# A change to a kernel

A Trainium2 kernel in raw Bass. Each change is traced through the code before it is run; then its result is given, and at the end why.

## The inputs

From the reference program:

~~~python
D_MODEL = 1024
BATCH = 1
SEQ = 1024
DEPTH = 1
DEC_BATCH = 1
DEC_SEQ = 64
PAST_LEN = 512
CHUNK = 64
QBLOCK = 128
EPS = 1e-6
MLA_HEADS = 8
Q_LORA = 256
KV_LORA = 128
NOPE_DIM = 64
ROPE_DIM = 32
V_DIM = 64
QK_DIM = NOPE_DIM + ROPE_DIM
ATT_WIDTH = MLA_HEADS * V_DIM
ROPE_BASE = 10000.0
GM_HEADS = 8
GM_HEAD_DIM = 64
GM_WIDTH = GM_HEADS * GM_HEAD_DIM
GM_CHUNK = 128
MIX_WIDTH = ATT_WIDTH + GM_WIDTH
IN_COLS = Q_LORA + KV_LORA + ROPE_DIM + 2 * GM_WIDTH
N_GROUPS = 4
EXPERTS_PER_GROUP = 8
N_EXPERTS = N_GROUPS * EXPERTS_PER_GROUP
TOP_K = 2
D_EXPERT = 256
MOE_BLOCK = 128
kernel_name = "hymba_mla_gmlp_hmoe_stream_step"
_drawn_inputs = setup_inputs
def setup_inputs(seed: int = 0) -> dict:
    key = jax.random.key(seed)
    ks = iter(jax.random.split(key, 40))
    def nrm(shape, scale):
        return jax.random.normal(next(ks), shape, jnp.float32) * scale
    def gain(shape):
        return 1.0 + nrm(shape, 0.02)
    L, D = DEPTH, D_MODEL
    return {
        "x_prompt": nrm((BATCH, SEQ, D), 1.0),
        "x_sample": nrm((DEC_BATCH, DEC_SEQ, D), 1.0),
        "cache_ckv": nrm((L, DEC_BATCH, PAST_LEN, KV_LORA), 1.0),
        "cache_krope": nrm((L, DEC_BATCH, PAST_LEN, ROPE_DIM), 1.0),
        "c_prompt": nrm((BATCH, D), 1.0),
        "c_sample": nrm((DEC_BATCH, D), 1.0),
        "w_ada": nrm((L, D, 6 * D), 0.3 * D ** -0.5),
        "b_ada": nrm((L, 6 * D), 0.01),
        "g_norm_mix": gain((L, D)),
        "w_in": nrm((L, D, IN_COLS), D ** -0.5),
        "g_q_lat": gain((L, Q_LORA)),
        "w_uq": nrm((L, Q_LORA, MLA_HEADS * QK_DIM), Q_LORA ** -0.5),
        "g_kv_lat": gain((L, KV_LORA)),
        "w_ukv": nrm((L, KV_LORA, MLA_HEADS * (NOPE_DIM + V_DIM)), KV_LORA ** -0.5),
        "g_qnorm": gain((L, QK_DIM)),
        "g_knorm": gain((L, QK_DIM)),
        "g_ln_v": gain((L, GM_WIDTH)),
        "b_ln_v": nrm((L, GM_WIDTH), 0.02),
        "w_spatial": nrm((L, GM_HEADS, GM_CHUNK, GM_CHUNK), GM_CHUNK ** -0.5),
        "b_spatial": gain((L, GM_HEADS, GM_CHUNK)),
        "g_out_attn": gain((L, ATT_WIDTH)),
        "g_out_gmlp": gain((L, GM_WIDTH)),
        "w_out": nrm((L, MIX_WIDTH, D), MIX_WIDTH ** -0.5),
        "g_norm_ffn": gain((L, D)),
        "w_router_group": nrm((L, D, N_GROUPS), D ** -0.5),
        "b_router_group": nrm((L, N_GROUPS), 0.01),
        "w_router_expert": nrm((L, D, N_EXPERTS), D ** -0.5),
        "b_router_expert": nrm((L, N_EXPERTS), 0.01),
        "w_gate_e": nrm((L, N_EXPERTS, D, D_EXPERT), D ** -0.5),
        "w_up_e": nrm((L, N_EXPERTS, D, D_EXPERT), D ** -0.5),
        "w_down_e": nrm((L, N_EXPERTS, D_EXPERT, D), D_EXPERT ** -0.5),
    }
def setup_inputs(seed=0):
    import zlib
    import numpy as np
    out = dict(_drawn_inputs(seed))
    spreads = {}
    factors = {'b_ada': 3.529,
     'g_q_lat': 8.0,
     'g_kv_lat': 7.297,
     'g_qnorm': 8.0,
     'g_knorm': 8.0,
     'g_ln_v': 2.8,
     'b_ln_v': 2.97,
     'b_spatial': 8.0,
     'g_out_attn': 8.0,
     'g_out_gmlp': 8.0,
     'g_norm_ffn': 8.0,
     'b_router_group': 8.0,
     'b_router_expert': 8.0}
    for name, (base, spread) in spreads.items():
        noise = np.random.default_rng([zlib.crc32(name.encode()), seed]).standard_normal(out[name].shape)
        drawn = base * np.exp(spread * noise) if base else spread * noise
        out[name] = __import__('jax').numpy.asarray(drawn.astype(out[name].dtype))
    for name, factor in factors.items():
        out[name] = (out[name] * factor).astype(out[name].dtype)
    return out
~~~

## The kernel

This version passes the check below. Parts that the changes do not touch are left out, as marked.

~~~python
from contextlib import ExitStack
import numpy as np
import concourse.bass as bass
from concourse import mybir
F32 = mybir.dt.float32
BF16 = mybir.dt.bfloat16
I32 = mybir.dt.int32
U32 = mybir.dt.uint32
ALU = mybir.AluOpType
ACT = mybir.ActivationFunctionType
AXX = mybir.AxisListType.X
P = 128
D = 1024
KD = D // P
NT = 8
# ... lines 16 to 24 left out
GW = 512
# ... lines 26 to 34 left out
ADA_COLS = 256
ADA_CHUNKS = 6 * D // ADA_COLS
# ... lines 37 to 43 left out
        self.sem, self.n = sem, 0
# ... lines 45 to 48 left out
    def __call__(self, ins, signal=None):
# ... lines 50 to 53 left out
class Banks:
# ... lines 55 to 64 left out
    def claim(self, pe, tag):
        b, _, before = self.at[tag]
# ... lines 67 to 71 left out
    def read(self, eng, tag):
        b, use, _ = self.at[tag]
# ... lines 74 to 93 left out
def build_in(nc, a, o, ctx):
    def sem(name):
        return nc.alloc_semaphore(name)
    cursor = [(nc.sbuf_base + 63) // 64 * 64]
    def sb(name, shape, dt=F32):
        n = int(np.prod(shape[1:])) * (2 if dt == BF16 else 4)
        t = nc.alloc_sbuf_tensor_at(name, list(shape), dt, offset=cursor[0])
        cursor[0] += (n + 31) // 32 * 32
        assert cursor[0] <= nc.sbuf_usable_end, (name, cursor[0])
        return t
# ... lines 104 to 112 left out
    gm_d = nc.dram_tensor("gmlp_scratch", (TOK, GW), F32).ap()
# ... lines 114 to 130 left out
    ones = sb("ones", [P, P])
# ... lines 132 to 135 left out
    W_in = sb("W_in", [P, KD, LAT + 2 * GW])
    W_out = sb("W_out", [P, KD, D])
    keep_out = cursor[0]
    W_uq = sb("W_uq", [P, 2, H * QK])
    W_ukv = sb("W_ukv", [P, H * (ND + VD)])
    c_in = sb("c_in", [P, 2, KD])
    c_act = sb("c_act", [P, KD, 2])
    A1 = sb("A1", [P, KD, 2])
    ada_w = sb("ada_w", [P, 3, KD, ADA_COLS])
    ada_row = sb("ada_row", [2, 2, ADA_COLS])
    xbuf = sb("xbuf", [P, 2, D])
    xn = sb("xn", [P, D])
    hT = sb("hT", [P, 2, KD, P])
    lat = sb("lat", [P, 2, LAT])
    latn = sb("latn", [P, QL + KVL])
    latT = sb("latT", [P, 3, P])
    u_sb = sb("u_sb", [P, 2, GW])
    gv = sb("gv", [P, GW])
    vrows = sb("vrows", [P, GW])
    qh = sb("qh", [P, H, QK])
    kh = sb("kh", [P, 2, H, QK])
# ... lines 157 to 163 stand in the diff
    sq_q = sb("sq_q", [P, H, QK])
    sq_k = sb("sq_k", [P, H, ND])
    rot = sb("rot", [P, H, RD])
    rot2 = sb("rot2", [P, H, RD])
    krot = sb("krot", [P, RD])
    ctmp = sb("ctmp", [P, RD])
    wsp = sb("wsp", [P, H, P])
    wspT = sb("wspT", [P, H, P])
    ln_g = sb("ln_g", [P, GW])
    ln_b = sb("ln_b", [P, GW])
    rope_q = sb("rope_q", [P, NT, 2 * RD])
    rope_k = sb("rope_k", [P, NT, 2 * RD])
    grope = sb("grope", [P, 2, 2 * RD])
    cck = sb("cck", [P, NC_, KVL + RD])
    st = sb("st", [P, 64])
    cursor[0] = keep_out
    kT = sb("kT", [QK, H, SEQ])
    vall = sb("vall", [P, NT, H * VD])
    qbuf = sb("qbuf", [P, 2, H, QK])
# ... lines 183 to 187 left out
    attn = sb("attn", [P, GW])
# ... lines 189 to 197 left out
    junk_v2 = sb("junk_v2", [P, GW])
# ... lines 199 to 249 left out
    s_ada = [sem(f"ada_chunk_loaded{i}") for i in range(3)]
    s_cache = sem("cache_loaded")
    s_wkv = sem("w_ukv_loaded")
    s_wlat = sem("w_in_lat_loaded")
    s_wgu = sem("w_in_gate_loaded")
    s_wgv = sem("w_in_value_loaded")
    s_wuq = sem("w_uq_loaded")
    s_wout = sem("w_out_loaded")
    s_x = [sem(f"x_loaded{i}") for i in range(2)]
    s_const = sem("pool_constants_ready")
    s_cact = sem("silu_c_ready")
    s_setup2 = sem("constants_ready")
    s_vec = sem("vectors_loaded")
    s_css = sem("cache_square_sums_ready")
    s_cn = sem("cache_normed")
    s_cT = sem("cache_transposed")
    s_fold1 = sem("gains_folded")
    s_wsp = sem("spatial_weights_ready")
    s_lss = sem("latent_square_sums_ready")
# ... lines 269 to 275 stand in the diff
    s_xn = sem("x_normed")
    s_hTa = sem("hT_by_act")
    s_hTv = sem("hT_by_dve")
    s_lat = sem("latents_copied")
    s_latn = sem("latents_normed")
    s_latT = sem("latents_transposed")
    s_proj = sem("projection_done")
    s_sqk = sem("k_squares_and_v_ready")
    s_u = sem("u_ready")
    s_gv = sem("gelu_v_ready")
    s_vr = sem("v_rows_ready")
    s_sqq = sem("q_squares_ready")
    s_kh = sem("k_ready")
    s_qh = sem("q_ready")
    s_gm = sem("gmlp_ready")
    s_out1 = {k: sem(f"stored_{k}") for k in ("lat0", "lat1", "k0", "k1", "v0", "v1", "q", "gm", "vs")}
    f1 = [sem(f"bank_filled{i}") for i in range(8)]
    e1 = [sem(f"bank_freed{i}") for i in range(8)]
    s_end1 = sem("projected")
    s_ms = sem("mean_squares_ready")
    s_rs = sem("reciprocal_roots_ready")
    act_step, dve_step, pool_step = (Signal(sem(f"{n}_step")) for n in ("act", "dve", "pool"))
# ... lines 298 to 303 stand in the diff
    key_order = [kt for t in range(NT + 1) for kt in kvs(t)] + [NT]
    kv_use = lambda kt: [(("kv0", kt), 3), (("kv1", kt), 3)]
    order1 = [(("ada", 0), 1), (("ada", 1), 1), ("vec", 1), (("adaT", 0), 1)]
    for j in range(2, SETUP_ADA):
        order1 += [(("ada", j), 1), (("adaT", j - 1), 1)]
    order1 += [(("adaT", SETUP_ADA - 1), 1), (("xT0", 0), 1), (("xT1", 0), 1), ("cT", 1), ("wsp0", 1), ("wsp1", 1)]
    for t in range(NT + 1):
# ... lines 311 to 326 stand in the diff
    b1 = Banks(psum, f1, e1, order1)
    s_ld2 = {k: [sem(f"{k}_reloaded{i}") for i in range(4 if k == "k" else 2)] for k in ("q", "k", "gm", "x")}
    s_vl = [sem(f"v_reloaded{i}") for i in range(2)]
    s_wr = sem("router_weights_loaded")
    s_qkT = sem("q_and_k_transposed")
    s_keys = sem("key_tile_consumed")
    s_S = [sem(f"scores_ready{i}") for i in range(2)]
    s_nmax = sem("row_max_ready")
    s_prob = sem("probabilities_ready")
    s_PT = sem("probabilities_transposed")
    s_O = sem("attention_accumulated")
    s_Ofree = sem("attention_copied")
    s_mrg = sem("merged_ready")
    s_mT = sem("merged_transposed")
    s_y = sem("out_projection_done")
    s_x2 = sem("residual_ready")
    s_x2sq = sem("residual_square_sum_ready")
    s_yfree = sem("out_projection_read")
    s_h2 = sem("ffn_input_ready")
# ... lines 346 to 367 left out
    def beside(s, h):
# ... lines 369 to 386 left out
    def uses(work, s, _):
# ... lines 388 to 396 left out
    for s, t in enumerate(seq):
        for h in range(H):
            order2 += [(("PT", t, h, j), 1) for j in range((len(blocks(t)) + 3) // 4)]
            for work in beside(s, h):
# ... lines 401 to 437 left out
    def bcast(ap, shape):
        return ap.broadcast_to(list(shape))
    def ada_rows(j):
        if j in END_ADA:
            c = (j - END_ADA[0]) * ADA_COLS
            return xn[0:2, c:c + ADA_COLS]
        return ada_row[0:2, j % 2, :]
    def store_tail(sp, s):
        t = seq[s]
        R = ROWS[t]
        sp.wait_ge(s_x2, s + 1)
        sp.dma_start(x2_d[P * t:P * t + R], x_att[:R, s % 2]).then_inc(s_st2[f"x2_{s % 2}"], 16)
        sp.wait_ge(s_h2, s + 1)
        sp.dma_start(h2_d[P * t:P * t + R], h2[:R]).then_inc(s_st2["h2"], 16)
    @block.sync
    def _(sp):
        sp.dma_start(c_in[:, 0, :], w["c_prompt"][0].rearrange("(p k) -> p k", k=KD)).then_inc(s_c, 16)
        sp.dma_start(c_in[:, 1, :], w["c_sample"][0].rearrange("(p k) -> p k", k=KD)).then_inc(s_c, 16)
# ... lines 456 to 462 stand in the diff
        win = w_in.rearrange("(k p) n -> p k n", p=P)
        ada(0)
        sp.dma_start(cck[:, :, 0:KVL], w["cache_ckv"][0, 0].rearrange("(c p) n -> p c n", p=P)).then_inc(s_cache, 16)
        sp.dma_start(cck[:, :, KVL:KVL + RD], w["cache_krope"][0, 0].rearrange("(c p) n -> p c n", p=P)).then_inc(s_cache, 16)
        ada(1)
        sp.dma_start(W_ukv[:], w["w_ukv"][0]).then_inc(s_wkv, 16)
        ada(2)
        x_load(0)
        for j in range(3, SETUP_ADA):
            ada(j)
        x_load(1)
        sp.dma_start(W_in[:, :, 0:LAT], win[:, :, 0:LAT]).then_inc(s_wlat, 16)
        sp.dma_start(W_in[:, :, LAT:LAT + GW], win[:, :, LAT:LAT + GW]).then_inc(s_wgu, 16)
        sp.dma_start(W_uq[:], w["w_uq"][0].rearrange("(k p) n -> p k n", p=P)).then_inc(s_wuq, 16)
        sp.dma_start(W_in[:, :, LAT + GW:], win[:, :, LAT + GW:]).then_inc(s_wgv, 16)
        def store_kv(kt):
            R = P if kt != SAMPLE else DEC
            order = key_order.index(kt) + 1
# ... lines 481 to 485 left out
        def store_gm(t):
# ... lines 487 to 491 left out
            sp.dma_start(gm_d[P * t:P * t + R], gm[:R]).then_inc(s_out1["gm"], 16)
        for t in range(NT + 1):
# ... lines 494 to 500 left out
            if t < NT:
                for j in loop_ada(t):
                    ada(j)
                if t == 0:
                    sp.wait_ge(s_const, 3)
# ... lines 506 to 514 left out
            if t == NT:
                for j in END_ADA[:3]:
                    ada(j)
            sp.wait_ge(s_qh, t + 1)
            sp.dma_start(q_d[P * t:P * t + R], qh[:R].rearrange("p h n -> p (h n)")).then_inc(s_out1["q"], 16)
        for j in END_ADA[3:]:
            ada(j)
        store_kv(NT)
        store_gm(NT)
        for k, m in (("lat0", 2 * (NT // 2 + 1)), ("lat1", 2 * (NT // 2)), ("k0", (NT + 2 + NC_) // 2), ("k1", (NT + 1 + NC_) // 2), ("v0", (NT + 2 + NC_) // 2), ("v1", (NT + 1 + NC_) // 2), ("q", NT + 1), ("gm", NT + 1), ("vs", 1)):
            sp.wait_ge(s_out1[k], 16 * m)
        sp.wait_ge(s_zst, 16 * NT)
        sp.sem_inc(s_end1, 1)
# ... lines 528 to 551 left out
        for s, t in enumerate(seq):
# ... lines 553 to 557 left out
            sp.dma_start(merged[:R, s % 2, GW:], gm_d[P * t:P * t + R]).then_inc(s_ld2["gm"][s % 2], 16)
# ... lines 559 to 567 left out
        sp.sem_inc(s_end2, 1)
# ... lines 569 to 614 left out
        sp.sem_inc(s_end4, 1)
# ... lines 616 to 620 left out
    def _(g):
        do = Serial(g, pool_step)
        do(g.memset(vecs[:], 0.0))
        g.sem_inc(s_const, 1)
        do(g.memset(ident[:], 0.0))
        do(g.affine_select(out=ident[:], in_=ident[:], compare_op=ALU.not_equal, fill=1.0, base=0, pattern=[[-1, P]], channel_multiplier=1))
        g.sem_inc(s_const, 1)
# ... lines 628 to 631 left out
        do(g.affine_select(out=tri[:], in_=tri[:], compare_op=ALU.is_gt, fill=0.0, base=0, pattern=[[1, P]], channel_multiplier=-1))
        do(g.memset(ones[:], 1.0))
        do(g.memset(mhalf[:], -0.5))
        do(g.memset(zeros[:], 0.0))
        g.sem_inc(s_const, 1)
        n_roots = 0
        def rstd(dst, src):
            nonlocal n_roots
            n_roots += 1
            g.wait_ge(s_ms, n_roots)
            do(g.tensor_scalar(dst, src, EPS, None, ALU.add))
            g.tensor_tensor(dst, dst, mhalf[:dst.shape[0], 0:dst.shape[1]], ALU.pow).then_inc(s_rs, 1)
        rstd(st[:, 16:20], st[:, 8:12])
        rstd(st[:, 2:3], st[:, 0:1])
        for t in range(NT + 1):
            R = ROWS[t]
            rstd(st[:R, 14:16], st[:R, 12:14])
            if t < NT:
                r = ROWS[t + 1]
                n = (t + 1) % 2
                rstd(st[:r, 2 + n:3 + n], st[:r, n:n + 1])
            for _ in kvs(t):
                rstd(st[:P, 32:40], st[:P, 32:40])
            if t:
                rstd(st[:P, 41:42], st[:P, 41:42])
            rstd(st[:R, 50:51], st[:R, 49:50])
            rstd(st[:R, 52:60], st[:R, 52:60])
        rstd(st[:DEC, 32:40], st[:DEC, 32:40])
        rstd(st[:DEC, 41:42], st[:DEC, 41:42])
        g.sem_inc(s_end1, 1)
# ... lines 662 to 665 left out
        g.sem_inc(s_setup2, 1)
        for s, t in enumerate(seq):
            if s:
                r = ROWS[seq[s - 1]]
                rstd(st2[:r, 42:43], st2[:r, 42:43])
            if s >= 2:
                r = ROWS[seq[s - 2]]
                rstd(st2[:r, 41:42], st2[:r, 40:41])
        rstd(st2[:, 42:43], st2[:, 42:43])
        for s in (LAST - 1, LAST):
            rstd(st2[:ROWS[seq[s]], 41:42], st2[:ROWS[seq[s]], 40:41])
        g.wait_ge(s_tab, 1)
        def gather(b, par, start):
# ... lines 679 to 682 left out
            g.sem_inc(s_idx, 1)
# ... lines 684 to 690 left out
        do.off = 0
# ... lines 692 to 694 left out
        def overflow(j):
# ... lines 696 to 699 left out
            g.sem_inc(s_idx, 1)
            g.indirect_dma_start(xg[:, 0], None, h2_d, bass.IndirectOffsetOnAxis(gi[:, 0:1].bitcast(U32), 0)).then_inc(s_xg[0], 16)
        overflow_blocks(g, n_ov, overflow)
        g.wait_ge(s_end4, 1)
        for t in range(NT + 1):
            R = ROWS[t]
            if t >= YBUF:
                g.wait_ge(s_yo, t - YBUF + 1)
            for k, dst in enumerate((y1b, y2b)):
                g.indirect_dma_start(dst[:R, t % YBUF], None, yb_d, bass.IndirectOffsetOnAxis(pos_i2[:R, k, t:t + 1].bitcast(U32), 0)).then_inc(s_g1[t % YBUF], 16)
    @block.tensor
    def _(pe):
        mm = nc.tensor.matmul
        tr = lambda out, in_, r: nc.tensor.transpose(out, in_, ident[:r, :r])
        def ada(j):
            pe.wait_ge(s_ada[j % 3], 16 * (j // 3 + 1))
            if j == 0:
                pe.wait_ge(s_cact, 1)
            ps = b1.claim(pe, ("ada", j))
            for k in range(KD):
# ... lines 720 to 730 stand in the diff
            R = P if kt != SAMPLE else DEC
            lhs = latT_c[:, kt - 9, :] if kt >= 9 else latT[:, 2, :R]
            for half in range(2):
                ps = b1.claim(pe, (f"kv{half}", kt))
                ins = mm(ps[:R, :], lhs, W_ukv[:, half * 512:(half + 1) * 512], start=True, stop=True)
                b1.full(ins, (f"kv{half}", kt))
        def xT_(t):
            R = ROWS[t]
            pe.wait_ge(s_xn, t + 1)
            for half in range(2):
                ps = b1.claim(pe, (f"xT{half}", t))
                for j in range(4):
                    k = 4 * half + j
                    ins = tr(ps[:, j * P:j * P + R], xn[:R, k * P:(k + 1) * P], R)
                b1.full(ins, (f"xT{half}", t))
        def proj(t, name, c0, n):
            R = ROWS[t]
            ps = b1.claim(pe, (name, t))
            for k in range(KD):
                ins = mm(ps[:R, 0:n], hT[:, t % 2, k, :R], W_in[:, k, c0:c0 + n], start=(k == 0), stop=(k == KD - 1))
            b1.full(ins, (name, t))
        def mix(t):
# ... lines 753 to 756 left out
            ps = b1.claim(pe, ("mix", t))
            for h in range(H):
                ins = mm(ps[:R, h * 64:(h + 1) * 64], wspT[:R, h, :R], vrows[:R, h * 64:(h + 1) * 64], start=True, stop=True)
            b1.full(ins, ("mix", t))
        for j in range(SETUP_ADA):
            ada(j)
            if j == 1:
                pe.wait_ge(s_const, 2)
# ... lines 765 to 767 left out
            if j:
                adaT([j - 1])
        adaT([SETUP_ADA - 1])
        xT_(0)
        pe.wait_ge(s_cn, 1)
        ps = b1.claim(pe, "cT")
        for c in range(NC_):
            ins = tr(ps[:, c * P:(c + 1) * P], cn[:, c, :], P)
        b1.full(ins, "cT")
        pe.wait_ge(s_params, 16 * 3)
        for half in range(2):
            ps = b1.claim(pe, f"wsp{half}")
            for j in range(4):
                ins = tr(ps[:, j * P:(j + 1) * P], wsp[:, 4 * half + j, :], P)
            b1.full(ins, f"wsp{half}")
        for t in range(NT + 1):
            R = ROWS[t]
            pe.wait_ge(s_hTa, t + 1)
            pe.wait_ge(s_hTv, t + 1)
            if t == 0:
                pe.wait_ge(s_wlat, 16)
            proj(t, "lat", 0, LAT)
            if t == 0:
                pe.wait_ge(s_cT, 1)
# ... lines 792 to 799 stand in the diff
            pe.wait_ge(s_latn, t + 1)
            ps = b1.claim(pe, ("latT", t))
            for j in range(3):
                ins = tr(ps[:, j * P:j * P + R], latn[:R, j * P:(j + 1) * P], R)
            b1.full(ins, ("latT", t))
            if t < NT:
# ... lines 806 to 816 stand in the diff
                pe.wait_ge(s_fold1, 2)
            for half in range(2):
                ps = b1.claim(pe, (f"q{half}", t))
                n = H * QK // 2
                for k in range(2):
                    ins = mm(ps[:R, 0:n], latT[:, k, :R], W_uq[:, k, half * n:(half + 1) * n], start=(k == 0), stop=(k == 1))
                b1.full(ins, (f"q{half}", t))
        for j in END_ADA[:2]:
            ada(j)
        kv(NT)
        mix(NT)
        for j in END_ADA[2:]:
            ada(j)
        adaT(END_ADA)
        pe.wait_ge(s_end1, 4)
        pe.wait_ge(s_fold, 1)
        pe.wait_ge(s_setup2, 1)
        nk, nv = 0, [0, 0]
        def S(s, h):
# ... lines 836 to 844 left out
            for c0 in range(0, n, 512):
# ... lines 846 to 849 left out
                ins = mm(out[:R, 0:m], qT[:, s % 2, h, :R], kT[:, h, k0 + c0:k0 + c0 + m], start=True, stop=not masked)
                if masked:
                    ins = mm(out[:R, m - DEC:m], mask_l[0:1, :R], mask_r[0:1, :], start=False, stop=True)
# ... lines 853 to 863 left out
        def O(s, h):
# ... lines 865 to 873 left out
            for b, r in bl:
                ins = mm(psum[7][:R, h * VD:(h + 1) * VD], probT[:r, u % 2, b, :R], vall[:r, slot0(t) + b, h * VD:(h + 1) * VD],
# ... lines 876 to 887 left out
        def out_(s, part):
# ... lines 889 to 894 left out
            for k in range(first, end):
                ins = mm(psum[6][:R, :], mT[:, k, :R], W_out[:, k, half * 512:(half + 1) * 512], start=(k == 0), stop=(k == KD - 1))
# ... lines 897 to 907 left out
        def router(s):
# ... lines 909 to 914 left out
            for k in range(KD):
                ins = mm(ps[:R, 0:NG + NE], h2T[:, k, :R], w_r[:, k, :], start=(k == 0), stop=(k == KD - 1))
# ... lines 917 to 950 left out
        for s in range(len(seq)):
            for h in range(H):
# ... lines 953 to 955 left out
                for name, of, part in beside(s, h):
# ... lines 957 to 973 left out
        mm(psum[0][:, 0:(NT + 1) * NE], tri[:], flat, start=True, stop=True)
        mm(psum[1][:, 0:(NT + 1) * NE], ones[:], flat, start=True, stop=True).then_inc(s_rank, 1)
        for k in range(2):
            pe.wait_ge(s_hot, k + 1)
            for t in range(NT + 1):
                R = ROWS[t]
                ins = mm(psum[2][:, 0:2 * NB], onehot[:R, k, t, :], bhot[:R, k, t].rearrange("p a b -> p (a b)"),
# ... lines 981 to 991 left out
        def gu(b, slot, nth):
# ... lines 993 to 995 left out
            for k in range(KD):
                mm(psum[2][:, 0:DE], xT[:, k, :], WG[:, slot, k, :], start=(k == 0), stop=(k == KD - 1))
            for k in range(KD):
                ins = mm(psum[3][:, 0:DE], xT[:, k, :], WU[:, slot, k, :], start=(k == 0), stop=(k == KD - 1))
# ... lines 1000 to 1005 left out
        def down(b, slot):
# ... lines 1007 to 1010 left out
            for half in range(2):
                for k in range(2):
                    ins = mm(psum[5 + half][:], hidT[:, k, :], WD[:, slot, k, half * 512:(half + 1) * 512], start=(k == 0), stop=(k == 1))
# ... lines 1014 to 1039 left out
        R = ROWS[seq[s]]
# ... lines 1041 to 1043 left out
    def _(act):
        do = Serial(act, act_step)
# ... lines 1046 to 1051 left out
        act.wait_ge(s_const, 1)
# ... lines 1053 to 1057 left out
        do(A(c_act[:].rearrange("p k v -> p v k"), c_in[:], ACT.Silu), Signal(s_cact))
# ... lines 1059 to 1063 left out
        act.dma_start(ln_g[:], bcast(w["g_ln_v"], [P, GW])).then_inc(s_params, 16)
        act.dma_start(ln_b[:], bcast(w["b_ln_v"], [P, GW])).then_inc(s_params, 16)
        def done(ins, sem):
            ins.then_inc(sem, 1)
        def kv(kt):
# ... lines 1069 to 1081 left out
            act.sem_inc(s_sqk, 1)
        def x_squares(t):
            R = ROWS[t]
            act.wait_ge(s_x[t % 2], 16 * (t // 2 + 1))
            do(A(junk[:R], xbuf[:R, t % 2], ACT.Square, scale=D ** -0.5, accum_out=st[:R, t % 2:t % 2 + 1]), sig[id(s_ss)])
        def hT_half(t):
            R = ROWS[t]
            v = prompt_or_sample(t)
            if t == 0:
                act.wait_ge(s_A1, 1)
            ps = b1.read(act, ("xT1", t))
            for j in range(4):
                k = 4 + j
                ins = A(hT[:, t % 2, k, :R], ps[:, j * P:j * P + R], ACT.Identity, bias=modT[:, k, v:v + 1], scale=A1[:, k, v:v + 1])
                if j < 3:
                    do(ins)
                else:
                    ins.then_inc(b1.free(("xT1", t)), 1)
            act.wait_ge(b1.free(("xT1", t)), b1.at[("xT1", t)][2] + 1)
            act.sem_inc(s_hTa, 1)
        def ada(j):
            ps = b1.read(act, ("ada", j))
            if j >= 2 and j not in END_ADA:
                act.wait_ge(s_modT, j - 1)
# ... lines 1106 to 1112 stand in the diff
                act.wait_ge(s_cache, 32)
                for c in range(NC_):
                    do(A(junk[:, 0:KVL], cck[:, c, 0:KVL], ACT.Square, scale=KVL ** -0.5, accum_out=st[:, 8 + c:9 + c]))
                act.sem_inc(s_css, 1)
            if j == 3:
                x_squares(0)
        hT_half(0)
        for t in range(NT + 1):
            R = ROWS[t]
            ps = b1.read(act, ("lat", t))
            if t >= 2:
                act.wait_ge(s_out1[f"lat{t % 2}"], 32 * (t // 2))
                act.wait_ge(s_kh, key_order.index(t - 2) + 1)
            done(A(lat[:R, t % 2], ps[:R, 0:LAT], ACT.Copy), b1.free(("lat", t)))
            act.wait_ge(b1.free(("lat", t)), b1.at[("lat", t)][2] + 1)
            act.sem_inc(s_lat, 1)
            if t:
                act.wait_ge(s_latn, t)
            do(A(junk[:R, 0:QL], lat[:R, t % 2, 0:QL], ACT.Square, scale=QL ** -0.5, accum_out=st[:R, 12:13]))
            do(A(junk[:R, 0:KVL], lat[:R, t % 2, QL:QL + KVL], ACT.Square, scale=KVL ** -0.5, accum_out=st[:R, 13:14]))
            act.sem_inc(s_lss, 1)
            if t < NT:
                x_squares(t + 1)
            for kt in kvs(t):
                kv(kt)
            ps = b1.read(act, ("u", t))
            if t >= 2:
                act.wait_ge(s_gm, t - 1)
            done(A(u_sb[:R, t % 2], ps[:R, :], ACT.Gelu_apprx_tanh), b1.free(("u", t)))
            act.wait_ge(b1.free(("u", t)), b1.at[("u", t)][2] + 1)
            act.sem_inc(s_u, 1)
            if t < NT:
                hT_half(t + 1)
            ps = b1.read(act, ("gv", t))
            if t:
                act.wait_ge(s_vr, t)
            done(A(gv[:R], ps[:R, :], ACT.Gelu_apprx_tanh), b1.free(("gv", t)))
# ... lines 1150 to 1156 stand in the diff
            for half in range(2):
                ps = b1.read(act, (f"q{half}", t))
                done(A(sq_q[:R, 4 * half:4 * half + 4], ps[:R, 0:384].rearrange("p (h n) -> p h n", n=QK), ACT.Square), b1.free((f"q{half}", t)))
            for half in range(2):
                act.wait_ge(b1.free((f"q{half}", t)), b1.at[(f"q{half}", t)][2] + 1)
            act.sem_inc(s_sqq, 1)
        for j in END_ADA[:2]:
            ada(j)
        kv(NT)
        for j in END_ADA[2:]:
            ada(j)
        act.sem_inc(s_end1, 1)
        act.wait_ge(s_end1, 4)
        nk = 0
        def turn(tag, half, dst, r, par=0):
            ps = b2.read(act, tag)
            src = ps[:QK, :].rearrange("p (h n) -> p h n", n=P)[:, :, :r]
            if dst is None:
                ins = A(qT[:, par, 4 * half:4 * half + 4, :r], src, ACT.Copy, scale=gqk[0:QK, 0:1])
# ... lines 1176 to 1180 left out
        def prep(s):
            t = seq[s]
            for kt in key_tiles[t]:
# ... lines 1184 to 1186 left out
                act.sem_inc(s_keys, 1)
# ... lines 1188 to 1191 left out
            act.sem_inc(s_qkT, 1)
# ... lines 1193 to 1205 left out
        for s in range(len(seq)):
            for h in range(H):
# ... lines 1208 to 1210 left out
                for name, of, _ in beside(s, h):
# ... lines 1212 to 1215 left out
        act.sem_inc(s_end2, 1)
        act.wait_ge(s_end2, 4)
        for v in range(2):
# ... lines 1219 to 1221 left out
            act.sem_inc(s_gmr, 1)
# ... lines 1223 to 1225 left out
        act.sem_inc(s_ry, 1)
# ... lines 1227 to 1253 left out
                b = i * 2 + (2 + u)
                silu(b + 1)
                xT_half(b + 2)
                y_half(b, u, i * 16 + 16)
        for b in range(NE - 2, NE):
            if b + 1 < NE:
                silu(b + 1)
            y_half(b, b % 2, 16 * (b // 2))
        n_ov = act.value_load(ovf_i[0:1, MAXOV:MAXOV + 1], min_val=0, max_val=MAXOV)
        def overflow(j):
            b = j + NE
            xT_half(b)
            silu(b)
            y_half(b, 0, j * 16 + 16 * (NE // 2))
        overflow_blocks(act, n_ov, overflow)
    @block.vector
    def _(dve):
        do = Serial(dve, dve_step)
        V = nc.vector
# ... lines 1273 to 1281 stand in the diff
            b, _, before = banks.at[tag]
            nread[tag] = nread.get(tag, 0) + 1
            dve.wait_ge(banks.free(tag), before + nread[tag] + (others.get(tag[0] if isinstance(tag, tuple) else tag, 0)))
        nread = {}
        others = {"kv0": 2, "kv1": 2, "q0": 1, "q1": 1}
# ... lines 1287 to 1292 stand in the diff
            tag = ("adaT", js[0])
            n = 2 * len(js)
            c = 2 * js[0]
            ps = b1.read(dve, tag)
# ... lines 1297 to 1306 stand in the diff
            R = ROWS[t]
            v = prompt_or_sample(t)
            ps = b1.read(dve, ("xT0", t))
            for k in range(4):
                ins = V.tensor_scalar(hT[:, t % 2, k, :R], ps[:, k * P:k * P + R], A1[:, k, v:v + 1], modT[:, k, v:v + 1], ALU.mult, ALU.add)
                if k < 3:
                    do(ins)
                else:
                    last_read(ins, ("xT0", t))
            signal(s_hTv)
        def turn(dst, src, table, pt, R, n):
            C = bcast(table[:R, pt:pt + 1, 0:RD], [R, n, RD])
            half = RD // 2
            do(V.tensor_tensor(rot[:R, 0:n], src, C, ALU.mult))
            for i in range(2):
                Sn = bcast(table[:R, pt:pt + 1, RD + half * i:RD + half * (i + 1)], [R, n, half])
                do(V.tensor_tensor(rot2[:R, 0:n, half * i:half * (i + 1)], src[:, :, half * (1 - i):half * (2 - i)], Sn, ALU.mult))
            do(V.tensor_tensor(dst, rot[:R, 0:n], rot2[:R, 0:n], ALU.add))
        def kv(kt):
            R = P if kt != SAMPLE else DEC
            n = key_order.index(kt)
            if kt >= 9:
                kr = cck[:R, kt - 9:kt - 8, KVL:KVL + RD]
                pt = kt - 9
            else:
                kr = lat[:R, kt % 2:kt % 2 + 1, QL + KVL:LAT]
                pt = kt if kt < NT else NC_
            turn(krot[:R].unsqueeze(1), kr, rope_k, pt, R, 1)
            do(V.tensor_tensor_reduce(ctmp[:R], kr[:, 0, :], kr[:, 0, :], 1.0, 0.0, ALU.mult, ALU.add, st[:R, 30:31]))
# ... lines 1336 to 1342 stand in the diff
                ps = b1.read(dve, (f"kv{half}", kt))
                v = ps[:R].rearrange("p (h n) -> p h n", n=ND + VD)[:, :, 0:ND]
                last_read(V.tensor_tensor(kh[:R, n % 2, 4 * half:4 * half + 4, 0:ND], v,
                                          bcast(st[:R, 32 + 4 * half:36 + 4 * half].unsqueeze(2), [R, 4, ND]), ALU.mult), (f"kv{half}", kt))
            do(V.tensor_tensor(kh[:R, n % 2, :, ND:], bcast(krot[:R].unsqueeze(1), [R, H, RD]), bcast(st[:R, 32:40].unsqueeze(2), [R, H, RD]), ALU.mult))
            signal(s_kh)
        for j in range(SETUP_ADA):
            ada([j])
            if j == 1:
                dve.wait_ge(s_css, 1)
                rstd()
                for c in range(NC_):
                    do(V.tensor_scalar(cn[:, c, :], cck[:, c, 0:KVL], st[:, 16 + c:17 + c], None, ALU.mult))
                signal(s_cn)
            if j == 3:
                x_norm(0)
        do(V.tensor_scalar(A1[:], modT[:, 8:16, :], 1.0, None, ALU.add))
        do(V.tensor_tensor(A1[:], A1[:], bcast(vT[:, R_G1:R_G1 + 8].unsqueeze(2), [P, KD, 2]), ALU.mult))
        signal(s_A1)
        hT_half(0)
        ps = b1.read(dve, "cT")
# ... lines 1364 to 1369 left out
        do(V.tensor_tensor(rope_k[:], rope_q[:], bcast(grope[:, 1:2, :], [P, NT, 2 * RD]), ALU.mult))
        do(V.tensor_tensor(rope_q[:], rope_q[:], bcast(grope[:, 0:1, :], [P, NT, 2 * RD]), ALU.mult))
        def late_constants():
            dve.wait_ge(s_params, 16 * 3)
            for half in range(2):
                ps = b1.read(dve, f"wsp{half}")
                last_read(V.tensor_copy(wspT[:, 4 * half:4 * half + 4, :], ps[:].rearrange("p (h n) -> p h n", n=P)), f"wsp{half}")
            do(V.memset(wspT[DEC:P, :, 0:DEC], 0.0))
            signal(s_wsp)
            dve.wait_ge(s_wuq, 16)
            for k in range(2):
                do(V.tensor_scalar(W_uq[:, k], W_uq[:, k], vT[:, R_GQL + k:R_GQL + k + 1], None, ALU.mult))
            signal(s_fold1)
        def mix(t):
            R = ROWS[t]
            ps = b1.read(dve, ("mix", t))
            if t:
                dve.wait_ge(s_out1["gm"], 16 * t)
# ... lines 1388 to 1410 stand in the diff
            signal(s_latT)
            if t < NT:
# ... lines 1413 to 1422 stand in the diff
            signal(s_vr)
# ... lines 1424 to 1430 stand in the diff
                ps = b1.read(dve, (f"q{half}", t))
                last_read(V.tensor_tensor(qh[:R, 4 * half:4 * half + 4], ps[:R, 0:384].rearrange("p (h n) -> p h n", n=QK),
                                          bcast(st[:R, 52 + 4 * half:56 + 4 * half].unsqueeze(2), [R, 4, QK]), ALU.mult), (f"q{half}", t))
            turn(qh[:R, :, ND:], qh[:R, :, ND:], rope_q, t if t < NT else NC_, R, H)
            signal(s_qh)
            if t:
                k = t - 1
                if k == 0:
                    dve.wait_ge(s_wout, 16)
                do(V.tensor_scalar(W_out[:, k], W_out[:, k], vT[:, R_GOA + k:R_GOA + k + 1], None, ALU.mult))
        kv(NT)
        mix(NT)
        ada(END_ADA)
        signal(s_end1)
        dve.wait_ge(s_end1, 4)
        do(V.tensor_tensor(gqk[0:ND], vT[0:ND, R_GQ:R_GQ + 1], vT[0:ND, R_GK:R_GK + 1], ALU.mult))
        do(V.memset(gqk[ND:QK], 1.0))
        do(V.tensor_scalar(gqk[0:QK], gqk[0:QK], QK ** -0.5, None, ALU.mult))
        do(V.tensor_scalar(A2T[:], modT[:, 32:40, :], 1.0, None, ALU.add))
        do(V.tensor_tensor(A2T[:], A2T[:], bcast(vT[:, R_G2:R_G2 + 8].unsqueeze(2), [P, KD, 2]), ALU.mult))
        signal(s_fold)
        perm = lambda ap: ap.rearrange("p (k q) -> p q k", q=P)
        rows_a = [(gate_a, A2, B2), [bc_next[:, j] for j in range(3)]]
        rows_of = lambda s: rows_a[0 if seq[s] == SAMPLE else 1]
        def residual(s, half):
            R = ROWS[seq[s]]
# ... lines 1457 to 1460 left out
            if half:
                dve.wait_ge(s_ld2["x"][s % 2], 16 * (s // 2 + 1))
                do(V.tensor_tensor(x_att[:R, s % 2], x_att[:R, s % 2], tmp2[:R], ALU.add))
                signal(s_x2)
        def tail_norm(s):
            R = ROWS[seq[s]]
            dve.wait_ge(s_x2sq, s + 1)
            rstd()
# ... lines 1469 to 1471 left out
            do(V.tensor_tensor(perm(h2[:R]), tmp2[:R].rearrange("p (q k) -> p q k", k=KD), rows_of(s)[2][:R].rearrange("p (q k) -> p q k", k=KD), ALU.add))
# ... lines 1473 to 1481 left out
        def router(s):
# ... lines 1483 to 1487 left out
            last_read(V.tensor_tensor(logits[:R, t, :], ps[:R, 0:NG + NE], b_r[:R], ALU.add), ("rt", t), b2)
# ... lines 1489 to 1528 left out
        def attention_rows(s):
            t = seq[s]
            R, c = ROWS[t], sums(s)
            if nkeys(t) > 512:
                do(V.tensor_tensor(st2[:R, c:c + 8], st2[:R, c:c + 8], st2[:R, c + 8:c + 16], ALU.add))
# ... lines 1534 to 1538 left out
            do(V.tensor_tensor_reduce(junk_v2[:R], attn[:R], attn[:R], 1.0 / GW, 0.0, ALU.mult, ALU.add, st2[:R, 42:43]))
            rstd()
            do(V.tensor_scalar(merged[:R, s % 2, 0:GW], attn[:R], st2[:R, 42:43], None, ALU.mult))
            dve.wait_ge(s_ld2["gm"][s % 2], 16 * (s // 2 + 1))
# ... lines 1543 to 1560 left out
        for s in range(len(seq)):
            for h in range(H):
# ... lines 1563 to 1565 left out
                for job in beside(s, h):
# ... lines 1567 to 1578 left out
        dve.sem_inc(s_end2, 2)
# ... lines 1580 to 1590 left out
        do(TS(rt[:, 19, 0, :], iota_f[:, 0:EG], -1.0, float(EG), ALU.mult, ALU.add))
# ... lines 1592 to 1597 left out
        do(V.tensor_reduce(T(6), big[:].rearrange("p t (e g) -> p t e g", g=NG), AXX, ALU.add))
        first_max(T(7), T(6), col(8), EG, desc(EG))
        do(TS(T(9), T(7), NEG, None, ALU.mult))
        do(TT(T(9), T(9), T(6), ALU.add))
# ... lines 1602 to 1608 left out
        do(TT(E[:], E1[:], E2[:], ALU.add))
        signal(s_E)
        dve.wait_ge(s_ry, 1)
        do(V.tensor_reduce(col(12), T(1, NG), AXX, ALU.add))
        do(TS(col(13), col(3), 1.0, None, ALU.add))
# ... lines 1614 to 1619 left out
        for t in range(1, NTT):
            do(TT(base[:, t, :], base[:, t - 1, :], big2[:, t - 1, :], ALU.add))
        do(TT(cnt[:, 0, :], base[:, NT, :], big2[:, NT, :], ALU.add))
        do(TT(base[:], base[:], psum[0][:, 0:NTT * NE].rearrange("p (t e) -> p t e", e=NE), ALU.add))
        do(TS(cmp_[:, 0, 0:MAXOV], iota_f[:, 0:MAXOV], float(P), float(P), ALU.mult, ALU.add))
        do(V.tensor_copy(thr[:], cmp_[:, 0, 0:MAXOV]))
        do(TT(cmp_[:], bcast(cnt[:, 0, :].unsqueeze(2), [P, NE, MAXOV]), bcast(thr[:].unsqueeze(1), [P, NE, MAXOV]), ALU.is_gt))
        do(V.tensor_reduce(cnt[:, 1, :], cmp_[:], AXX, ALU.add))
# ... lines 1628 to 1631 left out
        while k < NE:
            do(V.tensor_copy(cnt[:, dst, 0:k], cnt[:, src, 0:k]))
            do(TT(cnt[:, dst, k:], cnt[:, src, k:], cnt[:, src, 0:NE - k], ALU.add))
# ... lines 1635 to 1639 left out
        do(TS(cnt[:, 6, :], cnt[:, 4, :], float(NE - 1), float(P), ALU.add, ALU.mult))
# ... lines 1641 to 1643 left out
        do(TT(big[:], big[:], base[:], ALU.add))
        do(TT(big[:], big[:], bcast(cnt[:, 5:6, :], [P, NTT, NE]), ALU.add))
        for kk, Ek in enumerate((E1, E2)):
            do(TT(big2[:], big[:], Ek[:], ALU.mult))
            do(V.tensor_reduce(posf[:, kk, :], big2[:], AXX, ALU.add))
# ... lines 1649 to 1662 left out
        do(V.tensor_reduce(ovf[:, 0:MAXOV], cmp_[:].rearrange("p e j -> p j e"), AXX, ALU.add))
# ... lines 1664 to 1720 left out
        for t in range(NT + 1):
# ... lines 1722 to 1727 left out
            do(V.tensor_tensor(y1b[:R, p], y1b[:R, p], y2b[:R, p], ALU.add))
            do(V.tensor_tensor(y1b[:R, p], y1b[:R, p], gate_m[:R, v], ALU.mult))
            do(V.tensor_tensor(x2_all[:R, t], y1b[:R, p], x2_all[:R, t], ALU.add))
# ... lines 1731 to 1735 left out
_OUTS = [(1, SEQ, D), (1, DEC, D), (1, 1, SEQ, KVL), (1, 1, SEQ, RD), (1, 1, DEC, KVL), (1, 1, DEC, RD), (1, 1, DEC, GW)]
# ... lines 1737 to 1757 left out
~~~

## The check

Each version is built for the chip and then run in the instruction-level simulator with its race detector on. The run must end, and the outputs must be finite and agree with the reference within bounds. A version can fail by a data race, a semaphore race, a deadlock, NaN or inf, wrong values, a read of memory that it has not written, or a refusal by the build. The simulator fills memory that was never written with NaN and refuses most reads of bytes that still belong to an earlier tile.

## Change 1, to the kernel above

~~~diff
--- before.py
+++ after.py
@@ -157,7 +157,7 @@
     vh = sb("vh", [P, 2, H, VD])
     gm = sb("gm", [P, GW])
     junk = sb("junk", [P, D])
-    junk_v = sb("junk_v", [P, GW])
+    ada_acc = sb("ada_acc", [P, 2, ADA_COLS])
     zeros = sb("zeros", [P, D // 2])
     cn = sb("cn", [P, NC_, P])
     latT_c = sb("latT_c", [P, NC_, P])
@@ -269,7 +269,7 @@
     s_rx = sem("router_exponents_ready")
     s_ry = sem("router_exponentials_ready")
     s_A1 = sem("mix_scale_ready")
-    s_arow = sem("ada_rows_ready")
+    s_aused = [sem(f"ada_chunk_used{i}") for i in range(3)]
     s_modT = sem("ada_columns_ready")
     s_rope = sem("rotary_tables_loaded")
     s_ss = sem("x_square_sum_ready")
@@ -298,6 +298,7 @@
     SETUP_ADA = 8
     def loop_ada(t):
         return [SETUP_ADA + 2 * t, SETUP_ADA + 2 * t + 1] if t < NT // 2 else [SETUP_ADA + NT // 2 + t]
+    DVE_ADA = [loop_ada(t)[-1] for t in range(NT)]
     END_ADA = list(range(SETUP_ADA + NT + NT // 2, ADA_CHUNKS))
     def kvs(t):
         return ([9 + t] if t < NC_ else []) + ([t - 1] if t else [])
@@ -311,16 +312,14 @@
         order1 += [(("lat", t), 1)]
         for kt in kvs(t):
             order1 += kv_use(kt)
-        if t:
-            order1 += [(("adaT", loop_ada(t - 1)[0]), 1)]
         order1 += [(("u", t), 1), (("latT", t), 1)]
         if t < NT:
             order1 += [(("xT0", t + 1), 1), (("xT1", t + 1), 1)]
         if t:
-            order1 += [(("mix", t - 1), 1)]
+            order1 += [(("mix", t - 1), 1), (("adaT", loop_ada(t - 1)[0]), 1)]
         order1 += [(("gv", t), 1)]
         if t < NT:
-            order1 += [(("ada", j), 1) for j in loop_ada(t)]
+            order1 += [(("ada", j), 1) for j in loop_ada(t)[:-1]]
         order1 += [(("q0", t), 2), (("q1", t), 2)]
     order1 += [(("ada", j), 1) for j in END_ADA[:2]] + kv_use(NT) + [(("mix", NT), 1)]
     order1 += [(("ada", j), 1) for j in END_ADA[2:]] + [(("adaT", END_ADA[0]), 1)]
@@ -456,7 +455,7 @@
         ada_src = w_ada.rearrange("(p k) n -> p k n", k=KD)
         def ada(j):
             if j >= 3:
-                sp.wait_ge(s_arow, j - 2)
+                sp.wait_ge(s_aused[j % 3], j // 3)
             sp.dma_start(ada_w[:, j % 3], ada_src[:, :, j * ADA_COLS:(j + 1) * ADA_COLS]).then_inc(s_ada[j % 3], 16)
         def x_load(t):
             sp.dma_start(xbuf[:ROWS[t], t % 2], x_rows[t]).then_inc(s_x[t % 2], 16)
@@ -720,11 +719,16 @@
                 ins = mm(ps[0:2, 0:ADA_COLS], c_act[:, k, :], ada_w[:, j % 3, k, :], start=(k == 0), stop=(k == KD - 1))
             b1.full(ins, ("ada", j))
         def adaT(js):
-            pe.wait_ge(s_arow, js[-1] + 1)
+            for j in js:
+                pe.wait_ge(s_aused[j % 3], j // 3 + 1)
             ps = b1.claim(pe, ("adaT", js[0]))
             for i, j in enumerate(js):
                 for n in range(ADA_COLS // P):
                     c = 2 * (2 * i + n)
+                    if j in DVE_ADA:
+                        for v in range(2):
+                            ins = mm(ps[:, c + v:c + v + 1], ada_acc[:, v, n * P:(n + 1) * P], ones[:, 0:1], start=True, stop=True)
+                        continue
                     ins = tr(ps[:, c:c + 2], ada_rows(j)[:, n * P:(n + 1) * P], 2)
             b1.full(ins, ("adaT", js[0]))
         def kv(kt):
@@ -792,8 +796,6 @@
                 pe.wait_ge(s_fold1, 1)
             for kt in kvs(t):
                 kv(kt)
-            if t:
-                adaT(loop_ada(t - 1))
             if t == 0:
                 pe.wait_ge(s_wgu, 16)
             proj(t, "u", LAT, GW)
@@ -806,11 +808,14 @@
                 xT_(t + 1)
             if t:
                 mix(t - 1)
+                if t == 1:
+                    pe.wait_ge(s_const, 3)
+                adaT(loop_ada(t - 1))
             if t == 0:
                 pe.wait_ge(s_wgv, 16)
             proj(t, "gv", LAT + GW, GW)
             if t < NT:
-                for j in loop_ada(t):
+                for j in loop_ada(t)[:-1]:
                     ada(j)
             pe.wait_ge(s_latT, t + 1)
             if t == 0:
@@ -1106,7 +1111,7 @@
             ins = A(ada_rows(j), ps[0:2, 0:ADA_COLS], ACT.Copy)
             done(ins, b1.free(("ada", j)))
             act.wait_ge(b1.free(("ada", j)), b1.at[("ada", j)][2] + 1)
-            act.sem_inc(s_arow, 1)
+            act.sem_inc(s_aused[j % 3], 1)
         for j in range(SETUP_ADA):
             ada(j)
             if j == 1:
@@ -1150,7 +1155,7 @@
             act.wait_ge(b1.free(("gv", t)), b1.at[("gv", t)][2] + 1)
             act.sem_inc(s_gv, 1)
             if t < NT:
-                for j in loop_ada(t):
+                for j in loop_ada(t)[:-1]:
                     ada(j)
             if t:
                 act.wait_ge(s_qh, t)
@@ -1273,9 +1278,10 @@
         mark = {}
         def signal(s):
             dve.sem_inc(s, 1)
-        def rstd(n=[0]):
+        def rstd(beside=0, n=[0]):
             n[0] += 1
             dve.sem_inc(s_ms, 1)
+            ada_products(beside)
             dve.wait_ge(s_rs, n[0])
         def last_read(ins, tag, banks=b1):
             ins.then_inc(banks.free(tag), 1)
@@ -1287,6 +1293,7 @@
         def lat_norm(R, lat_ap, dst_q, dst_c, sq, sc):
             do(V.tensor_scalar(dst_q, lat_ap[:, 0:QL], sq, None, ALU.mult))
             do(V.tensor_scalar(dst_c, lat_ap[:, QL:QL + KVL], sc, None, ALU.mult))
+        dve.wait_ge(s_cact, 1)
         ps = b1.read(dve, "vec")
         last_read(V.tensor_copy(vT[:, 0:NVEC], ps[:, 0:NVEC]), "vec")
         def ada(js):
@@ -1297,10 +1304,32 @@
             last_read(V.tensor_tensor(modT[:, c:c + n, :], ps[:, 0:2 * n].rearrange("p (n v) -> p n v", v=2),
                                       bcast(vT[:, R_BADA + c:R_BADA + c + n].unsqueeze(2), [P, n, 2]), ALU.add), tag)
             dve.sem_inc(s_modT, len(js))
+        ada_at = [0, 0, 0, 0]
+        def ada_products(n):
+            for _ in range(n):
+                t, i = ada_at[0] // (2 * KD), ada_at[0] % (2 * KD)
+                if t >= ada_at[3]:
+                    return
+                j, k, v = DVE_ADA[t], i // 2, i % 2
+                if i == 0:
+                    dve.wait_ge(s_ada[j % 3], 16 * (j // 3 + 1))
+                chunk, c = ada_w[:, j % 3, k, :], c_act[:, k, v:v + 1]
+                if k == 0:
+                    ins = V.tensor_scalar(ada_acc[:, v], chunk, c, None, ALU.mult)
+                else:
+                    dve.wait_ge(dve_step.sem, ada_at[1 + v])
+                    ins = V.scalar_tensor_tensor(ada_acc[:, v], chunk, c, ada_acc[:, v], ALU.mult, ALU.add)
+                ins.then_inc(dve_step.sem, 1)
+                dve_step.n += 1
+                ada_at[1 + v] = dve_step.n
+                ada_at[0] += 1
+                if i == 2 * KD - 1:
+                    dve.wait_ge(dve_step.sem, dve_step.n)
+                    dve.sem_inc(s_aused[j % 3], 1)
         def x_norm(t):
             R = ROWS[t]
             dve.wait_ge(s_ss, t + 1)
-            rstd()
+            rstd(2)
             do(V.tensor_scalar(xn[:R], xbuf[:R, t % 2], st[:R, 2 + t % 2:3 + t % 2], None, ALU.mult))
             signal(s_xn)
         def hT_half(t):
@@ -1336,7 +1365,7 @@
             dve.wait_ge(s_sqk, n + 1)
             do(V.tensor_reduce(st[:R, 32:40], sq_k[:R], AXX, ALU.add))
             do(V.tensor_scalar(st[:R, 32:40], st[:R, 32:40], st[:R, 30:31], 1.0 / QK, ALU.add, ALU.mult))
-            rstd()
+            rstd(4)
             if n >= 2:
                 dve.wait_ge(s_out1[f"k{n % 2}"], 16 * (n // 2))
             for half in range(2):
@@ -1388,23 +1417,23 @@
             last_read(V.tensor_tensor(gm[:R].rearrange("p (h n) -> p h n", n=64), ps[:R].rearrange("p (h n) -> p h n", n=64),
                                       bcast(vT[:R, R_BSP:R_BSP + 8].unsqueeze(2), [R, H, 64]), ALU.add), ("mix", t))
             do(V.tensor_tensor(gm[:R], gm[:R], u_sb[:R, t % 2], ALU.mult))
-            do(V.tensor_tensor_reduce(junk_v[:R], gm[:R], gm[:R], 1.0 / GW, 0.0, ALU.mult, ALU.add, st[:R, 41:42]))
-            rstd()
+            do(V.tensor_tensor_reduce(u_sb[:R, t % 2], gm[:R], gm[:R], 1.0 / GW, 0.0, ALU.mult, ALU.add, st[:R, 41:42]))
+            rstd(2)
             do(V.tensor_scalar(gm[:R], gm[:R], st[:R, 41:42], None, ALU.mult))
             signal(s_gm)
         for t in range(NT + 1):
             R = ROWS[t]
             dve.wait_ge(s_lss, t + 1)
-            rstd()
+            rstd(2)
             lat_norm(R, lat[:R, t % 2], latn[:R, 0:QL], latn[:R, QL:], st[:R, 14:15], st[:R, 15:16])
             signal(s_latn)
             if t < NT:
                 x_norm(t + 1)
+            ada_products(2 * KD)
+            ada_at[3] = min(t + 1, NT)
             for kt in kvs(t):
                 kv(kt)
-            if t:
-                ada(loop_ada(t - 1))
-            else:
+            if t == 0:
                 late_constants()
             ps = b1.read(dve, ("latT", t))
             last_read(V.tensor_copy(latT[:, :, :R], ps[:, 0:3 * P].rearrange("p (k n) -> p k n", n=P)[:, :, :R]), ("latT", t))
@@ -1413,10 +1442,11 @@
                 hT_half(t + 1)
             if t:
                 mix(t - 1)
+                ada(loop_ada(t - 1))
             dve.wait_ge(s_gv, t + 1)
             do(V.bn_stats(st[:R, 42:48], gv[:R]))
             do(V.bn_aggr(st[:R, 48:50], st[:R, 42:48]))
-            rstd()
+            rstd(2)
             do(V.tensor_scalar(gv[:R], gv[:R], st[:R, 48:49], st[:R, 50:51], ALU.subtract, ALU.mult))
             do(V.tensor_tensor(vrows[:R], gv[:R], ln_g[:R], ALU.mult))
             do(V.tensor_tensor(vrows[:R], vrows[:R], ln_b[:R], ALU.add))
@@ -1424,7 +1454,7 @@
             dve.wait_ge(s_sqq, t + 1)
             do(V.tensor_reduce(st[:R, 52:60], sq_q[:R], AXX, ALU.add))
             do(V.tensor_scalar(st[:R, 52:60], st[:R, 52:60], 1.0 / QK, None, ALU.mult))
-            rstd()
+            rstd(4)
             if t:
                 dve.wait_ge(s_out1["q"], 16 * t)
             for half in range(2):
~~~

### Trace

1. Hunks in order.
 - `junk_v` [P,512] becomes `ada_acc` [P,2,256]. Both take 2048 bytes per partition.
 - `s_arow` becomes three `s_aused` semaphores, one per `ada_w` slot.
 - `DVE_ADA` is new. In `order1`, `adaT` moves behind `mix`, and `ada` loses each trip's last chunk.
 - SP `ada` waits on `s_aused[j % 3]`.
 - PE `adaT` waits on `s_aused` and adds matmuls of `ada_acc` against `ones`. Its call moves behind `mix(t - 1)`, and `ada` uses `[:-1]`.
 - ACT increments `s_aused` and uses `[:-1]`.
 - DVE `rstd` takes `beside`; a wait on `s_cact` and `ada_products` are added. The rstd calls carry 2 or 4, `mix` uses `u_sb` as scratch, and `ada(...)` moves behind `mix`.

2. Chunk lists. `loop_ada` gives t=0: 8,9; 1: 10,11; 2: 12,13; 3: 14,15; then 16, 17, 18, 19. `DVE_ADA` is [9,11,13,15,16,17,18,19] and `END_ADA` is 20..23. PE and ACT keep 8, 10, 12 and 14 in the loop. Both sides use the same slice, so no chunk is missed or doubled.

3. Are the `s_aused` counts right? Chunk j raises `s_aused[j % 3]` once, from ACT or DVE. Slot 0: chunks 0, 3 and 6 give 3, and chunk 9 by DVE gives 4. `adaT` for 9 waits `9 // 3 + 1` = 4, and SP's `ada(12)` waits 4. Chunk j+3 cannot be loaded before chunk j raises the count, so the two incrementing engines are ordered through the DMA. This closes.

4. Do the loads deadlock with DVE's earlier wait? Chunk 11 needs chunk 8, which ACT finishes in trip 0; chunk 13 needs 10 from trip 1; 15 needs 12. Chunk 12 needs 9, finished by `ada_products(2 * KD)` in trip 1; 16 needs 13; 22 needs 19, finished by DVE early in trip 8. The SP lines 494 to 500 before the load are left out. No cycle appears in the printed lines.

5. `ada_row` reuse: ACT's `ada(10)` waits `s_modT >= 9`. Setup gives 8 and DVE's `ada([8, 9])` in trip 1 gives 10, before the `gv` work. That closes. The last chunk, 19, is finished in trip 8, where the limit stays `min(9, 8)` = 8.

6. Operands and arithmetic. Each product is `ada_w` [P,256] times `c_act` [P,1], both SBUF from partition 0, legal on VectorE. The matmul has a 128 by 128 stationary operand, a [128,1] moving operand and a [128,1] PSUM output, all with `start=True`. It sums partitions of the k-sums, matching the `(p k)` layout and the columns of the transpose it replaces. `c_act` is covered by `dve.wait_ge(s_cact, 1)`, and `ones` by `pe.wait_ge(s_const, 3)`.

7. Does `u_sb` as scratch collide with ACT? ACT's write of `u` at t waits `s_gm >= t - 1`, which comes after `mix(t - 2)` on DVE, the last user of that slot. The product into `gm` is read earlier through `do`. This closes.

8. Dependent accumulations: `dve.wait_ge(dve_step.sem, ada_at[1 + v])` names the previous product of the same v. All increments of that semaphore come from VectorE, whose queue the Trainium skill's TensorE page gives as strict FIFO. The read-after-write closes.

9. Who orders reuse of `ada_acc`? Its middle index is v, so it holds one chunk only.
 - Trip 0, DVE: the limit becomes 1; `kv(9)` does 4 products, `gv` 2, q 4, which makes 10 of chunk 9.
 - Trip 1, DVE: `rstd(2)` twice makes 14, then `ada_products(2 * KD)` does 2 more and raises `s_aused[0]` to 4. Next comes `ada_at[3] = min(t + 1, NT)`, which is 2. `kv(10)` reaches `rstd(4)` with index 16, so t=1, i=0, and `tensor_scalar(ada_acc[:, v], ...)` overwrites both v with chunk 11.
 - PE, trip 1: lat, kv(10), kv(0), u, latT, xT(2), `mix(0)`, and only then `adaT([8, 9])`, which reads `ada_acc` for chunk 9.

10. Does any wait hold DVE until that read is over? At i == 0 the only one is `dve.wait_ge(s_ada[j % 3], ...)`, and SP's load of 11 waits for chunk 8's `s_aused`, raised by ACT. Later products wait only on `dve_step`. DVE first meets the result of `adaT` in `ada(loop_ada(t - 1))`, behind `mix(t - 1)`. By then trip 1 has issued 4 + 4 + 2 = 10 products of chunk 11.

11. Does a bank claim put PE in order by accident? The allocation inside `Banks` is left out. If banks rotate by eight, `adaT` reuses the bank of `kv1` for tile 10, freed by DVE behind the first four products; that would place those writes firmly before the read. The products in `kv(0)` and in `mix(0)`'s `rstd(2)` still have no such edge. `mix(0)`'s DVE part waits for PE's mix matmul, and PE issues `adaT` straight after it, while DVE writes products 8 and 9. Nothing orders these two.

12. Middle trip, t=3: chunk 13 finishes by the top of the trip, `kv(12)` begins chunk 15 in the same bytes, and `adaT([12, 13])` on PE still follows `mix(2)`. The clash repeats. At t=8 the limit stays 8, so no new chunk starts and the last read is clean.

13. Weighing: counts, banks and arithmetic close. The single `ada_acc` is overwritten by VectorE in trip 1 while TensorE's read of the former chunk is neither awaited nor ordered. Wrong modulation values would follow too, but unordered accesses to the same SBUF bytes are met first with the race detector on. The forecast is a data race on `ada_acc`.

Verdict before the run: it fails with a data race (chance of passing: 4 in 100).

### Result

The version failed with a data race.

~~~text
RaceCondition: Single-core race (core 0)
WRITE(ada_acc_86) without proper synchronization with prior op READ(ada_acc_86) which is PE instruction #192, but this WRITE is only synchronized with PE instructions through #162.
Prior Instruction I-1575 :  PE Matmult out=[dt.float32@bank3_set+4:[[512, 128], [1, 1]]] in=[dt.float32@ones_61_set:[[128, 128], [1, 1]], dt.float32@ada_acc_86_set:[[512, 128], [1, 128]]] start_tensor_calc=True stop_tensor_calc=True tile_size=(128, 128) tile_position=(0, 0) 
Current Instruction I-6296 : DVE TensorScalarPtr wait:S[dve_step]>=70 out=[dt.float32@ada_acc_86_set:[[512, 128], [1, 256]]] in=[dt.float32@ada_w_70_set+4608:[[6144, 128], [1, 256]], dt.float32@c_act_68_set+4:[[16, 128], [1, 1]], dt.float32@ada_acc_86_set:[[512, 128], [1, 256]]] op0=AluOpType.mult reverse0=False op1=AluOpType.add reverse1=False apply_transpose=False is_tensor_scalar_addr=False is_scalar_tensor_tensor=True is_tensor_tensor_scan=False negate_second_output=False  update:S[dve_step]++1
~~~

## Trying a fix

Step 9 found this. `ada_w_70_set+4608` and `c_act_68_set+4` give chunk 11, k=2, v=0: product index 4, first in `kv(0)`. PE's #192 is `adaT([8, 9])` reading v=0; DVE is ordered only through #162. The limit must rise after DVE receives that result.

~~~diff
--- before.py
+++ after.py
@@ -1431,5 +1431,4 @@
                 x_norm(t + 1)
             ada_products(2 * KD)
-            ada_at[3] = min(t + 1, NT)
             for kt in kvs(t):
                 kv(kt)
@@ -1444,4 +1443,5 @@
                 mix(t - 1)
                 ada(loop_ada(t - 1))
+            ada_at[3] = min(t + 1, NT)
             dve.wait_ge(s_gv, t + 1)
             do(V.bn_stats(st[:R, 42:48], gv[:R]))
~~~

DVE's `b1.read` of the `adaT` bank now precedes every first write of the next chunk. Six products remain in trip t, and the flush atop trip t+1 finishes all sixteen, so counts and buffers stay unchanged. The wait on `s_ada` only moves later, which adds no cycle in the printed lines. The remaining risk is a fault this race hid, such as a semaphore race on `s_aused` or a left-out SP wait. Chance of passing: 88 in 100.

The patched version passed the check.

The run confirms that raising the limit behind `ada(loop_ada(t - 1))` cures the race; the patched version was not run on a chip. The overlap given up is the products beside `kv` and `mix`: their `rstd(4)` and `rstd(2)` now find the chunk of trip t - 1 complete and the next not admitted. The flush grows from 2 products to 6 in trip 1, from none to 6 in trips 2 to 7, and from 2 to 8 in trip 8. The same slip shows in no other printed place.

## Why change 1 failed

The rule is in the code and the message: a write to reused bytes must be ordered after their last read, directly or through other waits. Before the change ACT alone filled `ada_row`, and its `s_modT` wait proved that DVE had received the transposes of the earlier rows. `ada_acc` had no such wait.

A chip would be harmed: if the banks rotate as in step 11, chunk 11's first four products are ordered before the read, and PE would sum chunk 11's partial products as chunk 9's (not run). The Trainium skill's overview calls unsynchronised access to one memory a real hazard.

The trace in hindsight. Steps 9 to 11 decided it, and they hold.

Step 11 rested on the unprinted `Banks` lines: "If banks rotate by eight". Counting `order1` from 0, `kv1` for tile 10 is entry 35 and `adaT` entry 43; both give 3 modulo 8, and the message prints bank3. The report falls on product 4 rather than 0 to 3, which also agrees with that step. Overwritten values stay not run. Step 4's load order rested on left-out SP lines; the failure does not settle it, though the patched version ran to its end.

To carry over. When work is spread into another engine's idle gaps through a single accumulator, find the wait that proves the consumer has read the finished result before the first product of the next round; a signal that the producer is done does not provide it.
